# Earlier GLU weight preparation, early GLU products inside the SSM batch loop, and y_feat loads of the last two batches shared between two DMA queues

A Trainium2 kernel in raw Bass, reviewed for correctness before it was run.

## The reference

~~~python
import math
import jax, jax.numpy as jnp
from jax import lax
import numpy as np
D_MODEL = 1024
BATCH = 1
SEQ = 512
DEPTH = 2
CHUNK = 64
N_META = 16
SSM_GROUP = 16
SSM_GROUPS = D_MODEL // SSM_GROUP
SSM_STATE = 64
SSM_DT_MIN = 1e-3
SSM_DT_MAX = 1e-1
N_HEADS = 16
N_KV_HEADS = 4
HEAD_DIM = 64
Q_PER_KV = N_HEADS // N_KV_HEADS
WINDOW = 128
WINDOW_CHUNKS = WINDOW // CHUNK
QKV_DIM = (N_HEADS + 2 * N_KV_HEADS) * HEAD_DIM
D_FF = -(-8 * D_MODEL // (3 * 256)) * 256
RMS_EPS = 1e-5
NEG_INF = -1e30
kernel_name = "interleaved_s5_swa_sink_hybrid"
def rms_norm(x, g):
    xf = x.astype(jnp.float32)
    y = xf * lax.rsqrt(jnp.mean(xf * xf, axis=-1, keepdims=True) + RMS_EPS)
    return y.astype(x.dtype) * g
def swiglu_ffn(h, w_gate, w_up, w_down):
    return (jax.nn.silu(h @ w_gate) * (h @ w_up)) @ w_down
def _linear_recurrence_combine(left, right):
    a_l, b_l = left
    a_r, b_r = right
    return (a_l * a_r, a_r * b_l + b_r)
def s5_mixer(h, lam_re, lam_im, log_dt, b_re, b_im, c_re, c_im, d_skip, w_glu_a, w_glu_b):
    bsz, length, _ = h.shape
    u = h.astype(jnp.float32).reshape(bsz, length, SSM_GROUPS, SSM_GROUP)
    lam = lax.complex(jnp.minimum(lam_re.astype(jnp.float32), -1e-4),
                      lam_im.astype(jnp.float32))
    dt = jnp.exp(log_dt.astype(jnp.float32))[:, None]
    lam_bar = jnp.exp(lam * dt)
    b_mat = lax.complex(b_re.astype(jnp.float32), b_im.astype(jnp.float32))
    b_bar = ((lam_bar - 1.0) / lam)[..., None] * b_mat
    c_mat = lax.complex(c_re.astype(jnp.float32), c_im.astype(jnp.float32))
    bu = jnp.einsum('blgp,gnp->blgn', u, b_bar)
    a_seq = jnp.broadcast_to(lam_bar[None, None], (1, length, SSM_GROUPS, SSM_STATE))
    _, states = lax.associative_scan(_linear_recurrence_combine, (a_seq, bu), axis=1)
    y = jnp.real(jnp.einsum('blgn,gpn->blgp', states, c_mat))
    y = y + d_skip.astype(jnp.float32).reshape(SSM_GROUPS, SSM_GROUP) * u
    g = jax.nn.gelu(y.reshape(bsz, length, D_MODEL)).astype(h.dtype)
    return (g @ w_glu_a) * jax.nn.sigmoid(g @ w_glu_b)
def _shift_chunks(t, j):
    if j == 0:
        return t
    pad = [(0, 0)] * t.ndim
    pad[1] = (j, 0)
    return jnp.pad(t, pad)[:, :t.shape[1]]
def sink_window_attention(h, w_qkv, b_qkv, sinks, w_o, b_o):
    bsz, length, _ = h.shape
    seq = length - N_META
    n_chunks = seq // CHUNK
    qkv = h @ w_qkv + b_qkv
    q = qkv[..., :N_HEADS * HEAD_DIM].reshape(bsz, length, N_KV_HEADS, Q_PER_KV, HEAD_DIM)
    k = qkv[..., N_HEADS * HEAD_DIM:(N_HEADS + N_KV_HEADS) * HEAD_DIM].reshape(
        bsz, length, N_KV_HEADS, HEAD_DIM)
    v = qkv[..., (N_HEADS + N_KV_HEADS) * HEAD_DIM:].reshape(bsz, length, N_KV_HEADS, HEAD_DIM)
    scale = 1.0 / math.sqrt(HEAD_DIM)
    sink = sinks.astype(jnp.float32).reshape(N_KV_HEADS, Q_PER_KV)
    q_m, k_m, v_m = q[:, :N_META], k[:, :N_META], v[:, :N_META]
    s_mm = jnp.einsum('bqkgd,bmkd->bkgqm', q_m, k_m).astype(jnp.float32) * scale
    sink_mm = jnp.broadcast_to(sink[None, :, :, None, None], s_mm.shape[:-1] + (1,))
    p_mm = jax.nn.softmax(jnp.concatenate([s_mm, sink_mm], axis=-1), axis=-1)[..., :-1]
    out_m = jnp.einsum('bkgqm,bmkd->bqkgd', p_mm.astype(v.dtype), v_m)
    out_m = out_m.reshape(bsz, N_META, N_HEADS * HEAD_DIM)
    q_r = q[:, N_META:].reshape(bsz, n_chunks, CHUNK, N_KV_HEADS, Q_PER_KV, HEAD_DIM)
    k_r = k[:, N_META:].reshape(bsz, n_chunks, CHUNK, N_KV_HEADS, HEAD_DIM)
    v_r = v[:, N_META:].reshape(bsz, n_chunks, CHUNK, N_KV_HEADS, HEAD_DIM)
    shifts = list(range(WINDOW_CHUNKS - 1, -1, -1))
    k_band = jnp.concatenate([_shift_chunks(k_r, j) for j in shifts], axis=2)
    v_band = jnp.concatenate([_shift_chunks(v_r, j) for j in shifts], axis=2)
    band_shift = jnp.repeat(jnp.array(shifts, dtype=jnp.int32), CHUNK)
    band_valid = (jnp.arange(n_chunks, dtype=jnp.int32)[:, None] - band_shift[None, :]) >= 0
    s_meta = jnp.einsum('bcqkgd,bmkd->bckgqm', q_r, k_m).astype(jnp.float32) * scale
    s_band = jnp.einsum('bcqkgd,bcskd->bckgqs', q_r, k_band).astype(jnp.float32) * scale
    s_band = jnp.where(band_valid[None, :, None, None, None, :], s_band, NEG_INF)
    sink_r = jnp.broadcast_to(sink[None, None, :, :, None, None], s_meta.shape[:-1] + (1,))
    p = jax.nn.softmax(jnp.concatenate([s_meta, s_band, sink_r], axis=-1), axis=-1)
    p_meta = p[..., :N_META].astype(v.dtype)
    p_band = p[..., N_META:-1].astype(v.dtype)
    out_r = (jnp.einsum('bckgqm,bmkd->bcqkgd', p_meta, v_m)
             + jnp.einsum('bckgqs,bcskd->bcqkgd', p_band, v_band))
    out_r = out_r.reshape(bsz, seq, N_HEADS * HEAD_DIM)
    out = jnp.concatenate([out_m, out_r], axis=1)
    return out @ w_o + b_o
def setup_inputs(seed: int = 0) -> dict:
    key = jax.random.key(seed)
    ks = jax.random.split(key, 24)
    n_ssm = (DEPTH + 1) // 2
    n_att = DEPTH // 2
    f32 = jnp.float32
    nrm = lambda k, shape, s: jax.random.normal(k, shape, f32) * s
    n_idx = jnp.arange(SSM_STATE, dtype=f32)
    return {
        "x": nrm(ks[0], (BATCH, SEQ, D_MODEL), 1.0),
        "meta_tokens": nrm(ks[1], (N_META, D_MODEL), 1.0),
        "ln_mix": 1.0 + nrm(ks[2], (DEPTH, D_MODEL), 0.02),
        "ln_ffn": 1.0 + nrm(ks[3], (DEPTH, D_MODEL), 0.02),
        "ssm_lam_re": -0.5 + nrm(ks[4], (n_ssm, SSM_GROUPS, SSM_STATE), 0.01),
        "ssm_lam_im": math.pi * n_idx[None, None, :] + nrm(ks[5], (n_ssm, SSM_GROUPS, SSM_STATE), 0.01),
        "ssm_log_dt": jax.random.uniform(ks[6], (n_ssm, SSM_GROUPS), f32,
                                         minval=math.log(SSM_DT_MIN), maxval=math.log(SSM_DT_MAX)),
        "ssm_b_re": nrm(ks[7], (n_ssm, SSM_GROUPS, SSM_STATE, SSM_GROUP), (2 * SSM_GROUP) ** -0.5),
        "ssm_b_im": nrm(ks[8], (n_ssm, SSM_GROUPS, SSM_STATE, SSM_GROUP), (2 * SSM_GROUP) ** -0.5),
        "ssm_c_re": nrm(ks[9], (n_ssm, SSM_GROUPS, SSM_GROUP, SSM_STATE), SSM_STATE ** -0.5),
        "ssm_c_im": nrm(ks[10], (n_ssm, SSM_GROUPS, SSM_GROUP, SSM_STATE), SSM_STATE ** -0.5),
        "ssm_d": nrm(ks[11], (n_ssm, D_MODEL), 1.0),
        "ssm_w_glu_a": nrm(ks[12], (n_ssm, D_MODEL, D_MODEL), D_MODEL ** -0.5),
        "ssm_w_glu_b": nrm(ks[13], (n_ssm, D_MODEL, D_MODEL), D_MODEL ** -0.5),
        "attn_w_qkv": nrm(ks[14], (n_att, D_MODEL, QKV_DIM), D_MODEL ** -0.5),
        "attn_b_qkv": nrm(ks[15], (n_att, QKV_DIM), 0.02),
        "attn_sinks": nrm(ks[16], (n_att, N_HEADS), 0.5),
        "attn_w_o": nrm(ks[17], (n_att, N_HEADS * HEAD_DIM, D_MODEL), (N_HEADS * HEAD_DIM) ** -0.5),
        "attn_b_o": nrm(ks[18], (n_att, D_MODEL), 0.02),
        "ffn_w_gate": nrm(ks[19], (DEPTH, D_MODEL, D_FF), D_MODEL ** -0.5),
        "ffn_w_up": nrm(ks[20], (DEPTH, D_MODEL, D_FF), D_MODEL ** -0.5),
        "ffn_w_down": nrm(ks[21], (DEPTH, D_FF, D_MODEL), D_FF ** -0.5),
        "ln_f": 1.0 + nrm(ks[22], (D_MODEL,), 0.02),
    }
def reference(x, meta_tokens, ln_mix, ln_ffn, ssm_lam_re, ssm_lam_im, ssm_log_dt,
              ssm_b_re, ssm_b_im, ssm_c_re, ssm_c_im, ssm_d, ssm_w_glu_a, ssm_w_glu_b,
              attn_w_qkv, attn_b_qkv, attn_sinks, attn_w_o, attn_b_o,
              ffn_w_gate, ffn_w_up, ffn_w_down, ln_f):
    bsz = x.shape[0]
    meta = jnp.broadcast_to(meta_tokens.astype(x.dtype)[None], (bsz, N_META, D_MODEL))
    h_res = jnp.concatenate([meta, x], axis=1)
    for i in range(DEPTH):
        j = i // 2
        h = rms_norm(h_res, ln_mix[i])
        if i % 2 == 0:
            mix = s5_mixer(h, ssm_lam_re[j], ssm_lam_im[j], ssm_log_dt[j],
                           ssm_b_re[j], ssm_b_im[j], ssm_c_re[j], ssm_c_im[j],
                           ssm_d[j], ssm_w_glu_a[j], ssm_w_glu_b[j])
        else:
            mix = sink_window_attention(h, attn_w_qkv[j], attn_b_qkv[j], attn_sinks[j],
                                        attn_w_o[j], attn_b_o[j])
        h_res = h_res + mix
        h_res = h_res + swiglu_ffn(rms_norm(h_res, ln_ffn[i]),
                                   ffn_w_gate[i], ffn_w_up[i], ffn_w_down[i])
    out = rms_norm(h_res, ln_f)
    return out[:, N_META:]
_drawn_inputs = setup_inputs
def setup_inputs(seed=0):
    import zlib
    import numpy as np
    out = dict(_drawn_inputs(seed))
    spreads = {}
    factors = {'ln_mix': 5.061,
     'ln_ffn': 2.93,
     'ssm_lam_re': 64.0,
     'attn_b_qkv': 2.863,
     'attn_sinks': 64.0,
     'attn_b_o': 19.821,
     'ln_f': 7.964}
    for name, (base, spread) in spreads.items():
        noise = np.random.default_rng([zlib.crc32(name.encode()), seed]).standard_normal(out[name].shape)
        drawn = base * np.exp(spread * noise) if base else spread * noise
        out[name] = __import__('jax').numpy.asarray(drawn.astype(out[name].dtype))
    for name, factor in factors.items():
        out[name] = (out[name] * factor).astype(out[name].dtype)
    return out
~~~

## The kernel before

This version passed the check below.

Parts that the change does not touch are left out, as marked.

~~~python
import math
from contextlib import ExitStack
import concourse.bass as bass
from concourse import mybir
F32 = mybir.dt.float32
F32R = mybir.dt.float32r
ALU = mybir.AluOpType
ACT = mybir.ActivationFunctionType
AX_X = mybir.AxisListType.X
P = 128
D = 1024
KB = D // P
SEQ, META = 512, 16
L = SEQ + META
HALF = L // 2
EPS = 1e-5
GROUPS, GROUP, STATE = 64, 16, 64
T = P // GROUP
C = L // T
CS = C - 1
PAIRS = GROUPS // 2
BATCHES = 8
TA = 8
PB = PAIRS // BATCHES
GB = 2 * PB
LOG2E = 1.0 / math.log(2.0)
ROUND = 1.5 * 2.0 ** 23
TWO_PI_HIGH = 6.28125
TWO_PI_LOW = 2 * math.pi - TWO_PI_HIGH
PI_BELOW = 3.1415925
LAM_NAMES = ("lam_bar_re", "lam_bar_im", "w_re", "w_im", "decay", "turn_re", "turn_im")
HEADS, KV_HEADS, HD = 16, 4, 64
CHUNK = 64
QB = 2 * CHUNK
BLOCKS = SEQ // QB
BAND = 2 * CHUNK
WIN = META + BAND
WINDOWS = SEQ // CHUNK - 1
HALVES = ((0, 0), (0, 1), (1, 0), (1, 1))
ROWS = 32
STEPS = KV_HEADS * BLOCKS
GLU_EARLY = 6
FIRST_QUERIES = 3
QUERY_STEPS = 2 * (KB - FIRST_QUERIES)
WO_STEPS = {QUERY_STEPS + i: (i % 2, 2 * (i // 2)) for i in range(STEPS - QUERY_STEPS)}
WO_EARLY = 2 * (len(WO_STEPS) // 2)
SCALE = 1.0 / math.sqrt(HD)
FF = -(-8 * D // (3 * 256)) * 256
FB = FF // P
DOWN_TILES = ((0, 6), (6, 6), (12, 5), (17, 5))
QUAD_GLU, N_GLU = 0, 4
QUAD_UP = (4, 28)
N_UP = FB // 2
QUAD_DOWN = (QUAD_UP[0] + N_UP, QUAD_UP[1] + N_UP)
N_DOWN = 4
QUAD_KV = QUAD_DOWN[0] + 2 * N_DOWN
QUAD_Q = QUAD_KV + 1
QUAD_WO = QUAD_Q + 2
assert QUAD_WO + 2 == QUAD_UP[1]
VEC = {"ln_ffn0": 0, "ln_mix1": 8, "ln_ffn1": 16, "ln_f": 24, "b_o": 32, "b_qkv": 40}
VECS = 52
STREAM_LINE, STREAM_SHIFT = 512, 256
FIRST = 256
def trunk(nc, x, meta_tokens, ln_mix, ln_ffn, lam_re, lam_im, log_dt, b_re, b_im, c_re, c_im,
          ssm_d, w_glu_a, w_glu_b, w_qkv, b_qkv, sinks, w_o, b_o, w_gate, w_up, w_down, ln_f, out):
    ctx = ExitStack()
    with ctx:
        def sb(name, shape, dt=F32, scope=ctx, align=32):
            return scope.enter_context(nc.sbuf_tensor(name, shape, dt, align_bytes=align))
        def streamed(name, shape, scope=ctx):
            sb(name + "_shift", [P, STREAM_SHIFT // 4], scope=scope, align=STREAM_LINE)
            return sb(name, shape, F32R, scope=scope)
        def sem(name):
            return ctx.enter_context(nc.semaphore(name))
        residual = sb("residual", [P, KB, L])
        raw = sb("raw", [P, 2, KB, 2 * P])
        powers = ExitStack()
        powr = sb("powr", [P, 2, T + 1, PAIRS], scope=powers)
        pow_t = sb("pow_t", [P, 2, 4, PAIRS], scope=powers)
        fine = sb("fine", [P, 2, PAIRS, TA + 1], scope=powers)
        powers.close()
        w_high = sb("w_high", [P, 2, KB, P], F32R, align=STREAM_LINE)
        skip = ExitStack()
        d_diag = sb("d_diag", [2 * GROUP, PAIRS, GROUP], scope=skip)
        skip.close()
        w_low = sb("w_low", [P, 2, KB, P], F32R, align=STREAM_LINE)
        diag_mask = sb("diag_mask", [2 * GROUP, GROUP])
        ident = sb("ident", [P, P])
        ones = sb("ones", [P, P])
        neg_half = sb("neg_half", [P, 8])
        vecs_row = sb("vecs_row", [VECS, P])
        vecs = sb("vecs", [P, VECS])
        q_bias = sb("q_bias", [P, KB])
        sink_row = sb("sink_row", [P, HEADS])
        mean_sq = sb("mean_sq", [P, 8])
        rstd = sb("rstd", [P, 8])
        banks = ctx.enter_context(nc.psum_tensor("banks", [P, 8, 512], F32))
        y_dram = nc.dram_tensor("y_dram", (BATCHES, T, GROUP, GB, C), F32, kind="Internal").ap()
        k_dram = nc.dram_tensor("k_dram", (BATCHES, PB, 2, GROUP, 2 * T - 1, GROUP), F32, kind="Internal").ap()
        early = ExitStack()
        row = {k: sb("row_" + k, [PAIRS, P], scope=early) for k in ("lam_re", "lam_im", "decay_arg", "angle")}
        cols_in = sb("cols_in", [P, 4, PAIRS], scope=early)
        col = {k: sb("col_" + k, [P, PAIRS], scope=early) for k in (
            "turns", "abs_angle", "sin", "cos", "mag", "t0", "t1", "t2", "t3", "lr1")}
        two = sb("two", [P, PAIRS], scope=early)
# ... lines 106 to 124 left out
        after_mixer = ExitStack()
        glu_high = streamed("glu_high", [P, KB, L], scope=after_mixer)
        glu_low = streamed("glu_low", [P, KB, L], scope=after_mixer)
        s5 = ExitStack()
        loaded = ExitStack()
# ... lines 130 to 135 left out
        k_lag = sb("k_lag", [P, 2, T, GROUP], scope=s5)
        k_toep = sb("k_toep", [P, 2, GB, P], scope=s5)
        turn = sb("turn", [P, 2, PB, 2, CS], scope=s5)
        turn_t = sb("turn_t", [P, PB, 2, TA, TA], scope=s5)
# ... lines 140 to 144 left out
        state = sb("state", [P, 2, 2, PB, CS], scope=s5)
        y_act = sb("y_act", [P, 2, GB, C], scope=s5)
        y_feat = sb("y_feat", [P, 2, T, C], scope=s5)
        inj_T = sb("inj_T", [P, PB, 2, P], scope=s5)
        u_state = sb("u_state", [P, GROUPS, C], scope=s5)
# ... lines 150 to 218 left out
        turn_ready, read_ready = sem("turn_ready"), sem("read_ready")
        v_ready, k_ready, k_copied, zeros_made = sem("v_ready"), sem("k_ready"), sem("k_copied"), sem("zeros_made")
        d_ready, state_ready, y_ready, gelu_ready, y_placed, y_stored, bbar_placed = sem("d_ready"), sem("state_ready"), sem("y_ready"), sem("gelu_ready"), sem("y_placed"), sem("y_stored"), sem("bbar_placed")
        gt_rounded, gt_split, pairs_cleared = sem("gt_rounded"), sem("gt_split"), sem("pairs_cleared")
        fine_ready, powers_ready, k_stored, zeros_stored = sem("fine_ready"), sem("powers_ready"), sem("k_stored"), sem("zeros_stored")
        kv_scaled, kv_ready, pads_cleared, v_tr, v_rows_ready = sem("kv_scaled"), sem("kv_ready"), sem("pads_cleared"), sem("v_tr"), sem("v_rows_ready")
# ... lines 225 to 263 left out
        def _(sp):
            def load_tile(quad, tile, src, rows=KB, wait=True):
                if wait:
                    sp.wait_ge(w_split, 4 * quad + 2 * tile - 2)
                sp.dma_start(raw[:, tile, 0:rows, :], src).then_inc(raw_loaded[tile], 16)
# ... lines 269 to 299 left out
            gain_v = ln_mix[0:1].rearrange("o (r j q) -> o j r q", j=2, q=GROUP)
            for j in range(2):
                sp.dma_start(gain_nat[j * STATE:(j + 1) * STATE], gain_v[:, j].to_broadcast([STATE, PAIRS, GROUP])).then_inc(gain_loaded, 16)
            for j in range(2):
                sp.dma_start(gain_diag[j * GROUP:(j + 1) * GROUP], gain_v[:, j].to_broadcast([GROUP, PAIRS, GROUP])).then_inc(consts_loaded, 16)
                sp.dma_start(d_diag[j * GROUP:(j + 1) * GROUP],
                             ssm_d.rearrange("o (r j q) -> o j r q", j=2, q=GROUP)[:, j].to_broadcast([GROUP, PAIRS, GROUP])).then_inc(consts_loaded, 16)
            sp.dma_start(sink_row[:], sinks[0:1, :].to_broadcast([P, HEADS])).then_inc(consts_loaded, 16)
            for name, v, n in (("ln_ffn0", ln_ffn[0], KB), ("ln_mix1", ln_mix[1], KB), ("ln_ffn1", ln_ffn[1], KB),
                               ("ln_f", ln_f, KB), ("b_o", b_o[0], KB), ("b_qkv", b_qkv[0], 12)):
                sp.dma_start(vecs_row[VEC[name]:VEC[name] + n, :], v.rearrange("(k p) -> k p", p=P)).then_inc(consts_loaded, 16)
            for i in range(N_GLU):
                if i == 1:
                    sp.wait_ge(zeros_made, 1)
                    sp.dma_start(k_dram.rearrange("b r j q t c -> (b r j q) (t c)")[:, 0:(T - 1) * GROUP].rearrange("(p m) n -> p m n", p=P),
                                 k_toep[:, 0, 0:BATCHES, 0:(T - 1) * GROUP]).then_inc(zeros_stored, 16)
                    place_lags(0)
                    for b in range(BATCHES):
                        if b + 1 < BATCHES:
                            place_lags(b + 1)
                if i == 1:
                    b = BATCHES - 1
                    sp.wait_ge(y_stored, 16 * BATCHES)
                    sp.wait_ge(gt_split, b - 1)
                    for g in range(GB // 2, GB):
                        sp.dma_start(y_feat[g * GROUP:(g + 1) * GROUP, b % 2],
                                     y_dram[b, :, :, g, :].rearrange("s q c -> q s c")).then_inc(y_placed, 16)
                load_tile(i, 0, by_rows(w_glu_b[0])[:, :, 2 * P * i:2 * P * (i + 1)], wait=i > 0)
                load_tile(i, 1, by_rows(w_glu_a[0])[:, :, 2 * P * i:2 * P * (i + 1)], wait=i > 0)
            def load_ffn(layer):
                with sp.Fori(0, N_UP, 1) as i:
                    load_tile(QUAD_UP[layer] + i, 0, by_rows(w_gate[layer])[:, :, bass.ds(i * (2 * P), 2 * P)])
                    load_tile(QUAD_UP[layer] + i, 1, by_rows(w_up[layer])[:, :, bass.ds(i * (2 * P), 2 * P)])
                with sp.Fori(0, N_DOWN, 1) as i:
                    for t, (k0, nk) in enumerate(DOWN_TILES):
                        load_tile(QUAD_DOWN[layer] + 2 * i + t // 2, t % 2,
                                  by_rows(w_down[layer])[:, k0:k0 + nk, bass.ds(i * (2 * P), 2 * P)], rows=nk)
            load_ffn(0)
            qkv = by_rows(w_qkv[0])
            load_tile(QUAD_KV, 0, qkv[:, :, HEADS * HD:HEADS * HD + 2 * P])
            load_tile(QUAD_KV, 1, qkv[:, :, HEADS * HD + 2 * P:HEADS * HD + 4 * P])
            for kv in range(2):
                load_tile(QUAD_Q, kv, qkv[:, :, 2 * P * kv:2 * P * (kv + 1)])
            sp.wait_ge(kv_ready, 2)
            sp.dma_start(k_t[0:HD, :, 1, :], k_t[HD:P, :, 0, :]).then_inc(keys_swapped, 16)
            sp.dma_start(k_t[HD:P, :, 1, :], k_t[0:HD, :, 0, :]).then_inc(keys_swapped, 16)
            for kv in range(2, KV_HEADS):
                load_tile(QUAD_Q + kv // 2, kv % 2, qkv[:, :, 2 * P * kv:2 * P * (kv + 1)])
# ... lines 348 to 356 left out
        def _(pool):
# ... lines 358 to 382 left out
            def turns(b):
# ... lines 384 to 386 left out
                if b >= 1:
                    pool.wait_ge(turn_ready, b)
                shape = [P, GB, TA, TA]
                grid = turn[:, b % 2].rearrange("p r i c -> p (r i) c")[:, :, 0:TA * TA]
                cross = turn_t[:].rearrange("p r i a f -> p (r i) a f")
# ... lines 392 to 396 left out
            def reads(b):
                pr = slice(b * PB, (b + 1) * PB)
                if b >= 3:
                    pool.wait_ge(y_ready, b - 2)
                shape = [P, GB, T, GROUP]
                table = read[:, b % 3].rearrange("p r i t q -> p (r i) t q")[:, :, 1:, :]
                cross = read_t[:].rearrange("p r i t q -> p (r i) t q")
# ... lines 404 to 455 left out
        def _(act):
            def round_weights(quad, off, wait=True):
                quad, off = quad + off // 4, off % 4
                slot, j = off // 2, off % 2
                act.wait_ge(raw_loaded[slot], 16 * (quad + 1))
                if wait:
                    act.wait_ge(w_used, 4 * quad + off - 1)
                nc.scalar.copy(w_high[:, j], raw[:, slot, :, j * P:(j + 1) * P]).then_inc(w_rounded, 1)
# ... lines 464 to 521 left out
            def read_starts(b):
# ... lines 523 to 525 left out
                nc.scalar.copy(read[:, b % 3].rearrange("p r i t q -> p (r i) t q")[:, :, 0, :],
                               c_pair[:, pr].rearrange("p r i q -> p (r i) q")).then_inc(starts_ready, 1)
            def lags(b):
                act.wait_ge(k_ready, b + 1)
                if b >= 2:
                    act.wait_ge(k_stored, 16 * (b - 1))
                nc.scalar.copy(k_lag[:, b % 2].rearrange("p t c -> p (t c)"), banks[:, 4, 0:P]).then_inc(k_copied, 1)
            def gelu(b):
                act.wait_ge(y_ready, b + 1)
                if b >= 2:
                    act.wait_ge(y_stored, 16 * (b - 1))
                nc.scalar.activation(y_act[:, b % 2].rearrange("p (r j) c -> p j r c", j=2),
                                     banks[:, 6:8, 0:4 * C].rearrange("p j (r c) -> p j r c", r=PB),
                                     ACT.Gelu_apprx_tanh).then_inc(gelu_ready, 1)
            def store_outputs(b):
                act.wait_ge(gelu_ready, b + 1)
                nc.scalar.dma_start(y_dram[b].rearrange("s q g c -> (s q) (g c)"),
                                    y_act[:, b % 2].rearrange("p g c -> p (g c)")).then_inc(y_stored, 16)
            def load_outputs(b):
                act.wait_ge(y_stored, 16 * (b + 1))
                if b >= 2:
                    act.wait_ge(gt_split, b - 1)
                for g in range(GB if b < BATCHES - 1 else GB // 2):
                    nc.scalar.dma_start(y_feat[g * GROUP:(g + 1) * GROUP, b % 2],
                                        y_dram[b, :, :, g, :].rearrange("s q c -> q s c")).then_inc(y_placed, 16)
            def round_input(b):
                act.wait_ge(y_placed, 16 * GB * (b + 1))
                nc.scalar.copy(glu_high[:, b], y_feat[:, b % 2].rearrange("p s c -> p (s c)")).then_inc(gt_rounded, 1)
            read_starts(0)
            read_starts(1)
            front(0)
            lags(0)
            side(0)
            front(1)
            side(1)
            for b in range(BATCHES):
                if b + 2 < BATCHES:
                    read_starts(b + 2)
                if b + 1 < BATCHES:
                    lags(b + 1)
                if b >= 1:
                    load_outputs(b - 1)
                if b + 2 < BATCHES:
                    side(b + 2)
                    front(b + 2)
                if b >= 1:
                    round_input(b - 1)
                if b == BATCHES - 2:
                    round_weights(QUAD_GLU, 0, wait=False)
                    round_weights(QUAD_GLU, 1, wait=False)
                gelu(b)
                store_outputs(b)
            load_outputs(BATCHES - 1)
            round_input(BATCHES - 1)
            def updated(k, m, n, gain):
                act.wait_ge(added, k + 1)
                act.wait_ge(sq_added, k)
                a, e = (0, L) if n == L else (META, L)
                if gain != "ln_f":
                    x_m = rows(x1_high, m, 0, SEQ) if gain == "ln_ffn1" else rows(x_high, m, a, e)
                    nc.scalar.mul(x_m, rows(residual, m, a, e), gain_of(gain, m)).then_inc(x_rounded, 1)
                nc.scalar.activation(square[:, a:e], rows(residual, m, a, e), ACT.Square).then_inc(squared, 1)
            def gated(quad, it, func, n):
                for j in range(2):
                    act.wait_ge(w_used, 4 * quad + j + 1)
                    if it > 0:
                        act.wait_ge(up_taken, 2 * it - 1 + j)
                    nc.scalar.activation(tokens_of(gate[:, j], n), bank_view(2 * j, n), func).then_inc(gate_ready, 1)
                    round_weights(quad, 2 + j)
                for j in range(2):
                    round_weights(quad, 4 + j)
            for i in range(N_GLU):
                gated(QUAD_GLU + i, i, ACT.Sigmoid, L)
                for j in range(2):
                    updated(2 * i + j, 2 * i + j, L, "ln_ffn0")
# ... lines 601 to 603 left out
            def feed_forward(layer, n, it0, adds0, index, gain):
                a, e = (0, L) if n == L else (META, L)
                def up(i, first=False):
                    quad = QUAD_UP[layer] + i
                    for j in range(2):
                        round_weights(quad, 2 + j)
                        if first and j == 0:
                            spread_norm(index, n)
                        act.wait_ge(pre_ready, 2 * i + (2 * N_UP * layer + j + 1))
                        nc.scalar.activation(gate[:, j, a:e], gate[:, j, a:e], ACT.Silu).then_inc(gate_ready, 1)
                    for j in range(2):
                        round_weights(quad, 4 + j)
                        act.wait_ge(up_taken, 2 * i + (2 * it0 + j + 1))
                        nc.scalar.copy(layer_rows(a_high, a1_high, 2 * i + j, n), prod[:, j, a:e]).then_inc(a_rounded, 1)
                def down(i, last):
                    quad = QUAD_DOWN[layer] + 2 * i
                    for off in range(6):
                        round_weights(quad, 2 + off)
                    for j in range(2):
                        if not last:
                            round_weights(quad, 8 + j)
                        updated(2 * i + (adds0 + j), 2 * i + j, n, gain)
                up(0, first=True)
                with act.Fori(1, N_UP, 1) as i:
                    up(i)
                if layer == 0:
                    with act.Fori(0, N_DOWN, 1) as i:
                        down(i, False)
                else:
                    with act.Fori(0, N_DOWN - 1, 1) as i:
                        down(i, False)
                    down(N_DOWN - 1, True)
            feed_forward(0, L, N_GLU, KB, 0, "ln_mix1")
            for off in range(4):
                round_weights(QUAD_KV, 2 + off)
                if off == 0:
                    spread_norm(1, L)
# ... lines 641 to 669 left out
            for i in range(2):
                round_weights(QUAD_Q, 2 + i)
                query_block(i)
            act.wait_ge(v_tr, 1)
# ... lines 674 to 678 left out
            ins.then_inc(v_rows_ready, 1)
            round_weights(QUAD_Q, 4)
            query_block(2)
            for s in range(STEPS + 2):
# ... lines 683 to 701 left out
        def _(dve):
# ... lines 703 to 706 left out
            def step(ins):
                mark(ins)
                dve.wait_ge(dve_step, steps[0])
            def split_weights(quad, off):
                quad, off = quad + off // 4, off % 4
                slot, j = off // 2, off % 2
# ... lines 713 to 715 left out
            TT, TS, STT = nc.vector.tensor_tensor, nc.vector.tensor_scalar, nc.vector.scalar_tensor_tensor
# ... lines 717 to 858 left out
            nc.vector.memset(decay_row[:], 0.0).then_inc(rows_cleared, 1)
            flat = lambda ap: ap.rearrange("p r c -> p (r c)")
            def split_input(b):
                dve.wait_ge(gt_rounded, b + 1)
                TT(glu_low[:, b], y_feat[:, b % 2].rearrange("p s c -> p (s c)"), glu_high[:, b], ALU.subtract).then_inc(gt_split, 1)
            make_injection(1)
            for b in range(BATCHES):
                pr = slice(b * PB, (b + 1) * PB)
                tr, ti = (turn[:, b % 2, :, i].unsqueeze(1).to_broadcast([P, 2, PB, CS]) for i in range(2))
                v, cross, out = state_banks(), zt[:].rearrange("p i r c -> p i (r c)"), state[:, b % 2].rearrange("p i r c -> p i (r c)")
                v4 = v.rearrange("p i (r c) -> p i r c", c=CS)
                dve.wait_ge(turn_ready, b + 1)
                dve.wait_ge(side_ready, b + 1)
                dve.wait_ge(v_ready, b + 1)
                TT(zt[:], v4, ti, ALU.mult)
                step(TT(v4, v4, tr, ALU.mult))
                TT(v[:, 0], v[:, 0], cross[:, 1], ALU.add)
                step(TT(v[:, 1], v[:, 1], cross[:, 0], ALU.subtract))
                for i in range(2):
                    ins = nc.vector.tensor_tensor_scan(v[:, i], flat(decay_row[:, b % 2]), v[:, i], 0.0, ALU.mult, ALU.add)
                step(ins)
                TT(zt[:], v4, ti, ALU.mult)
                step(TT(v4, v4, tr, ALU.mult))
                if b >= 2:
                    dve.wait_ge(y_ready, b - 1)
                TT(out[:, 0], v[:, 0], cross[:, 1], ALU.subtract)
                TT(out[:, 1], v[:, 1], cross[:, 0], ALU.add).then_inc(state_ready, 1)
                if b + 2 < BATCHES:
                    make_injection(b + 2)
                if 2 <= b < BATCHES - 1:
                    split_input(b - 2)
            dve.wait_ge(k_ready, BATCHES)
            split_weights(QUAD_GLU, 0)
            split_input(BATCHES - 3)
            split_weights(QUAD_GLU, 1)
            split_input(BATCHES - 2)
            split_input(BATCHES - 1)
            dve.wait_ge(read_ready, BATCHES)
            step(nc.vector.memset(sq_sum[:], 0.0))
            def updated(k, m, n, gain):
                a, e = (0, L) if n == L else (META, L)
                if gain != "ln_f":
                    dve.wait_ge(x_rounded, k + 1)
                    high, low = (x1_high, x1_low) if gain == "ln_ffn1" else (x_high, x_low)
                    x0, x1 = (0, SEQ) if gain == "ln_ffn1" else (a, e)
                    STT(rows(low, m, x0, x1), rows(residual, m, a, e), gain_of(gain, m), rows(high, m, x0, x1),
                        ALU.mult, ALU.subtract).then_inc(x_split, 1)
                else:
                    dve.wait_ge(added, k + 1)
                    TS(rows(scaled, m, a, e), rows(residual, m, a, e), gain_of(gain, m), None, ALU.mult).then_inc(scaled_ready, 1)
                dve.wait_ge(squared, k + 1)
                TT(sq_sum[:, a:e], sq_sum[:, a:e], square[:, a:e], ALU.add).then_inc(sq_added, 1)
            for i in range(N_GLU):
                quad = QUAD_GLU + i
                for j in range(2):
                    split_weights(quad, 2 + j)
                for j in range(2):
                    dve.wait_ge(w_used, 4 * quad + 2 + j + 1)
# ... lines 917 to 920 left out
                    TT(res, res, prod[:, j].rearrange("p (s c) -> p s c", s=T), ALU.add).then_inc(added, 1)
                    split_weights(quad, 4 + j)
                for j in range(2):
                    updated(2 * i + j, 2 * i + j, L, "ln_ffn0")
# ... lines 925 to 935 left out
            def feed_forward(layer, n, it0, adds0, index, gain):
                a, e = (0, L) if n == L else (META, L)
                def up(i, first=False):
                    quad = QUAD_UP[layer] + i
                    for j in range(2):
                        if first and j == 0:
                            split_weights(quad, 2)
                            dve.wait_ge(rstd_copied, index + 1)
                        dve.wait_ge(w_used, 4 * quad + (j + 1))
                        TT(tokens_of(gate[:, j], n), bank_view(2 * j, n), tokens_of(rstd_row[:], n), ALU.mult).then_inc(pre_ready, 1)
                        if not (first and j == 0):
                            split_weights(quad, 2 + j)
                    for j in range(2):
                        dve.wait_ge(w_used, 4 * quad + (2 + j + 1))
                        dve.wait_ge(gate_scaled, 2 * i + (2 * N_UP * layer + j + 1))
                        TT(tokens_of(prod[:, j], n), bank_view(4 + 2 * j, n), tokens_of(gate[:, j], n), ALU.mult).then_inc(up_taken, 1)
                        split_weights(quad, 4 + j)
                        dve.wait_ge(a_rounded, 2 * i + (2 * N_UP * layer + j + 1))
                        TT(layer_rows(a_low, a1_low, 2 * i + j, n), prod[:, j, a:e], layer_rows(a_high, a1_high, 2 * i + j, n),
                           ALU.subtract).then_inc(a_split, 1)
                def down(i, last):
                    quad = QUAD_DOWN[layer] + 2 * i
                    for off in range(6):
                        split_weights(quad, 2 + off)
                    for j in range(2):
                        dve.wait_ge(w_used, 4 * quad + (6 + j + 1))
                        r_m = rows(residual, 2 * i + j)
                        TT(tokens_of(r_m, n), tokens_of(r_m, n), bank_view(2 * j, n), ALU.add).then_inc(added, 1)
                        if not last:
                            split_weights(quad, 8 + j)
                        updated(2 * i + (adds0 + j), 2 * i + j, n, gain)
                up(0, first=True)
                with dve.Fori(1, N_UP, 1) as i:
                    up(i)
                if layer == 0:
                    with dve.Fori(0, N_DOWN, 1) as i:
                        down(i, False)
                else:
                    with dve.Fori(0, N_DOWN - 1, 1) as i:
                        down(i, False)
                    down(N_DOWN - 1, True)
            norm(0, L)
# ... lines 978 to 982 left out
            for off in range(4):
                split_weights(QUAD_KV, 2 + off)
                if off == 0:
                    dve.wait_ge(rstd_copied, 2)
# ... lines 987 to 1054 left out
        def _(pe):
            def product(quad, off, first_k, nk, xh, xl, bank, n, start=True, stop=True, each=None, w_k=0, used=True):
                quad, off = quad + off // 4, off % 4
                j = off % 2
# ... lines 1059 to 1113 left out
            def injection(b, h):
# ... lines 1115 to 1119 left out
                for r_ in range(h * PB // 2, (h + 1) * PB // 2):
                    for i in range(2):
                        n = 2 * r_ + i
                        o = banks[:, n // 4, (n % 4) * P:(n % 4 + 1) * P]
                        nc.tensor.matmul(o, inj[:, r_, i].rearrange("p t q -> p (t q)"), ident[:], start=True, stop=False)
                        ins = nc.tensor.matmul(o, inj_t[:, r_, 1 - i].rearrange("p t q -> p (t q)"), (ident if i else neg_ident)[:],
                                               start=False, stop=True)
                ins.then_inc(inj_tr, 1)
            def additions(b):
# ... lines 1129 to 1132 left out
                for r_ in range(PB):
                    for j in range(2):
                        for i in range(2):
                            ins = nc.tensor.matmul(banks[j * STATE:(j + 1) * STATE, 2 + i, r_ * CS:(r_ + 1) * CS],
                                                   inj_T[:, r_, i, j * STATE:(j + 1) * STATE],
                                                   u_state[:, b * GB + 2 * r_ + j, 0:CS], start=True, stop=True)
                ins.then_inc(v_ready, 1)
            def lags(b):
                pe.wait_ge(read_ready, b + 1)
                if b == 0:
# ... lines 1143 to 1150 left out
                for i in range(2):
# ... lines 1152 to 1155 left out
                    if i == 0:
                        for r_ in range(PB):
                            nc.tensor.matmul(lag_rows(r_)[:, 0:GROUP], ident[0:2 * GROUP, 0:2 * GROUP], d_diag[:, b * PB + r_, :],
                                             start=False, stop=False)
                ins.then_inc(k_ready, 1)
            def outputs(b, pairs):
                if 0 in pairs:
                    pe.wait_ge(toep_placed, 16 * T * (b + 1))
                    pe.wait_ge(state_ready, b + 1)
                    if b >= 1:
                        pe.wait_ge(gelu_ready, b)
                for r_ in pairs:
                    c0 = r_ * C
                    for j in range(2):
                        nc.tensor.matmul(banks[:, 6 + j, c0:c0 + C], k_toep[:, b % 2, 2 * r_ + j, :],
                                         u_state[:, b * GB + 2 * r_ + j, :], start=True, stop=False)
                    for i in range(2):
                        for j in range(2):
                            hs = slice(j * STATE, (j + 1) * STATE)
                            ins = nc.tensor.matmul(banks[:, 6 + j, c0 + 1:c0 + C],
                                                   read[hs, b % 3, r_, i, 1:T + 1].rearrange("p t q -> p (t q)"),
                                                   state[hs, b % 2, i, r_, :], start=False, stop=i == 1)
                if PB - 1 in pairs:
                    ins.then_inc(y_ready, 1)
            def early_glu(off):
                product(QUAD_GLU, off, 0, GLU_EARLY, glu_high, glu_low, 2 * off, L, stop=False, used=False,
                        each=lambda k: pe.wait_ge(gt_split, k + 1))
            for b in range(2):
                for h in range(2):
                    injection(b, h)
                if b == 0:
                    lags(0)
                    additions(0)
            for b in range(BATCHES):
                if b + 1 < BATCHES:
                    additions(b + 1)
                if b + 2 < BATCHES:
                    lags(b + 1)
                if b + 2 < BATCHES:
                    injection(b + 2, 0)
                outputs(b, (0, 1))
                if b + 2 < BATCHES:
                    injection(b + 2, 1)
                outputs(b, (2, 3))
                if b + 2 == BATCHES - 1:
                    lags(BATCHES - 1)
            early_glu(0)
            early_glu(1)
            for k in range(GLU_EARLY, KB):
                pe.wait_ge(gt_split, k + 1)
                for off in range(2):
                    product(QUAD_GLU, off, 0, 1, glu_high, glu_low, 2 * off, L, start=False, stop=k == KB - 1,
                            w_k=k, used=k == KB - 1)
            for i in range(N_GLU):
                for off in range(4):
                    if i > 0:
                        pe.wait_ge(gate_ready if off < 2 else up_taken, 2 * i + (off % 2 - 1))
                    elif off < 2:
                        continue
                    elif off == 3:
                        pe.wait_ge(gelu_ready, BATCHES)
                    product(QUAD_GLU + i, off, 0, KB, glu_high, glu_low, 2 * off, L)
            def mean(index, n):
                tt, nt, c0 = norm_tiles(n)
                pe.wait_ge(sq_added, KB * (index + 1))
                for t in range(nt):
                    ins = nc.tensor.matmul(banks[0:tt, 3 if index == 3 else 7, t:t + 1], sq_sum[:, c0 + t * tt:c0 + (t + 1) * tt], ones[:, 0:1],
                                           start=True, stop=True)
                ins.then_inc(mean_summed, 1)
# ... lines 1225 to 1231 left out
            def first_quad(quad, index, n, bank_free, up_free, x=(x_high, x_low)):
                for off in range(4):
# ... lines 1234 to 1237 left out
                    if off >= 2 and up_free is not None:
                        pe.wait_ge(up_taken, up_free + off - 2)
                    product(quad, off, 0, KB, *x, 2 * off, n,
                            each=(lambda k: pe.wait_ge(x_split, KB * index + k + 1)) if off == 0 else None)
                    if off == 0:
                        mean(index, n)
                    if off == 1:
                        spread(index, n)
            def feed_forward(layer, n, it0, adds0, index, bank_free):
# ... lines 1247 to 1249 left out
                with pe.Fori(1, N_UP, 1) as i:
                    for off in range(4):
                        if off < 2:
                            pe.wait_ge(pre_ready, 2 * i + (2 * N_UP * layer + off - 1))
                        else:
                            pe.wait_ge(up_taken, 2 * i + (2 * it0 + off % 2 - 1))
                        product(QUAD_UP[layer] + i, off, 0, KB, *x, 2 * off, n)
                def down(i):
                    q = QUAD_DOWN[layer] + 2 * i
                    for off in range(8):
                        k0, nk = DOWN_TILES[off // 2]
                        if off < 2:
                            pe.wait_ge(added, 2 * i + (adds0 - 1 + off))
                        if off == 2:
                            pe.wait_ge(a_split, 2 * N_UP * (layer + 1))
                        product(q, off, k0, nk, *acts, 2 * (off % 2), n, start=off < 2, stop=off >= 6)
                pe.wait_ge(pre_ready, 2 * N_UP * (layer + 1))
                pe.wait_ge(a_split, 2 * N_UP * (layer + 1) - 2)
# ... lines 1268 to 1271 left out
            def query_block(i, half=None):
# ... lines 1273 to 1277 left out
                n = KB if half is None else KB // 2
                product(QUAD_Q, i, 0, n, x_high, x_low, i % 2, SEQ, start=half != 1, stop=half != 0,
                        w_k=KB // 2 if half == 1 else 0, used=half != 0)
            def scores(s):
                kv, b = s // BLOCKS, s % BLOCKS
# ... lines 1283 to 1343 left out
            for s in range(STEPS + 2):
# ... lines 1345 to 1352 left out
                if s in WO_STEPS:
                    m, k0 = WO_STEPS[s]
                    if k0 == 0:
                        pe.wait_ge(q_scaled, KB - 1 + m)
                    pe.wait_ge(o_split, (k0 // 2 + 1) * BLOCKS)
                    product(QUAD_WO, m, 0, 2, o_high, o_low, m, SEQ, start=k0 == 0, stop=False, w_k=k0, used=False)
            pe.wait_ge(o_split, STEPS)
# ... lines 1360 to 1378 left out
_INS = ["x", "meta_tokens", "ln_mix", "ln_ffn", "ssm_lam_re", "ssm_lam_im", "ssm_log_dt", "ssm_b_re", "ssm_b_im",
        "ssm_c_re", "ssm_c_im", "ssm_d", "ssm_w_glu_a", "ssm_w_glu_b", "attn_w_qkv", "attn_b_qkv", "attn_sinks",
        "attn_w_o", "attn_b_o", "ffn_w_gate", "ffn_w_up", "ffn_w_down", "ln_f"]
def kernel(**inputs):
# ... lines 1383 to 1388 left out
    for name in _INS:
        a = _np.ascontiguousarray(inputs[name])
        arrays[f"in_{name}"] = a
        args.append(nc.dram_tensor(f"in_{name}", a.shape, _mybir.dt.from_np(a.dtype), kind="ExternalInput").ap())
    args.append(nc.dram_tensor("out", (1, SEQ, D), F32, kind="ExternalOutput").ap())
# ... lines 1394 to 1397 left out
~~~

## The change

The change shortens the hand-over from the S5 mixer to its GLU. The first GLU weight blocks are rounded and split while the last SSM batches still run, with `d_diag` moved under the second half of `w_low` so that the first half is free sooner. PE starts accumulating GLU products for finished feature blocks between the output matmuls. ACT issues gelu and the store ahead of rounding, and half of the `y_feat` loads for batches 6 and 7 go to the SP queue.

~~~diff
--- before.py
+++ after.py
@@ -80,8 +80,9 @@
         fine = sb("fine", [P, 2, PAIRS, TA + 1], scope=powers)
         powers.close()
         w_high = sb("w_high", [P, 2, KB, P], F32R, align=STREAM_LINE)
         skip = ExitStack()
+        sb("w_low_first", [P, KB, P], scope=skip, align=STREAM_LINE)
         d_diag = sb("d_diag", [2 * GROUP, PAIRS, GROUP], scope=skip)
         skip.close()
         w_low = sb("w_low", [P, 2, KB, P], F32R, align=STREAM_LINE)
         diag_mask = sb("diag_mask", [2 * GROUP, GROUP])
@@ -317,14 +318,14 @@
                     for b in range(BATCHES):
                         if b + 1 < BATCHES:
                             place_lags(b + 1)
                 if i == 1:
-                    b = BATCHES - 1
-                    sp.wait_ge(y_stored, 16 * BATCHES)
-                    sp.wait_ge(gt_split, b - 1)
-                    for g in range(GB // 2, GB):
-                        sp.dma_start(y_feat[g * GROUP:(g + 1) * GROUP, b % 2],
-                                     y_dram[b, :, :, g, :].rearrange("s q c -> q s c")).then_inc(y_placed, 16)
+                    for b in range(BATCHES - 2, BATCHES):
+                        sp.wait_ge(y_stored, 16 * (b + 1))
+                        sp.wait_ge(gt_split, b - 1)
+                        for g in range(GB // 2, GB):
+                            sp.dma_start(y_feat[g * GROUP:(g + 1) * GROUP, b % 2],
+                                         y_dram[b, :, :, g, :].rearrange("s q c -> q s c")).then_inc(y_placed, 16)
                 load_tile(i, 0, by_rows(w_glu_b[0])[:, :, 2 * P * i:2 * P * (i + 1)], wait=i > 0)
                 load_tile(i, 1, by_rows(w_glu_a[0])[:, :, 2 * P * i:2 * P * (i + 1)], wait=i > 0)
             def load_ffn(layer):
                 with sp.Fori(0, N_UP, 1) as i:
@@ -544,9 +545,9 @@
             def load_outputs(b):
                 act.wait_ge(y_stored, 16 * (b + 1))
                 if b >= 2:
                     act.wait_ge(gt_split, b - 1)
-                for g in range(GB if b < BATCHES - 1 else GB // 2):
+                for g in range(GB if b < BATCHES - 2 else GB // 2):
                     nc.scalar.dma_start(y_feat[g * GROUP:(g + 1) * GROUP, b % 2],
                                         y_dram[b, :, :, g, :].rearrange("s q c -> q s c")).then_inc(y_placed, 16)
             def round_input(b):
                 act.wait_ge(y_placed, 16 * GB * (b + 1))
@@ -557,26 +558,32 @@
             lags(0)
             side(0)
             front(1)
             side(1)
-            for b in range(BATCHES):
+            for b in range(BATCHES - 1):
+                if b >= 1:
+                    gelu(b - 1)
+                    store_outputs(b - 1)
                 if b + 2 < BATCHES:
                     read_starts(b + 2)
-                if b + 1 < BATCHES:
                     lags(b + 1)
+                else:
+                    round_weights(QUAD_GLU, 1, wait=False)
+                if b >= 2:
+                    round_input(b - 2)
                 if b >= 1:
                     load_outputs(b - 1)
                 if b + 2 < BATCHES:
                     side(b + 2)
                     front(b + 2)
-                if b >= 1:
-                    round_input(b - 1)
-                if b == BATCHES - 2:
+                if b + 2 == BATCHES - 1:
+                    lags(BATCHES - 1)
                     round_weights(QUAD_GLU, 0, wait=False)
-                    round_weights(QUAD_GLU, 1, wait=False)
+            for b in range(BATCHES - 2, BATCHES):
                 gelu(b)
                 store_outputs(b)
-            load_outputs(BATCHES - 1)
+                round_input(b - 1)
+                load_outputs(b)
             round_input(BATCHES - 1)
             def updated(k, m, n, gain):
                 act.wait_ge(added, k + 1)
                 act.wait_ge(sq_added, k)
@@ -884,14 +891,16 @@
                 TT(out[:, 0], v[:, 0], cross[:, 1], ALU.subtract)
                 TT(out[:, 1], v[:, 1], cross[:, 0], ALU.add).then_inc(state_ready, 1)
                 if b + 2 < BATCHES:
                     make_injection(b + 2)
+                if b == BATCHES - 2:
+                    dve.wait_ge(k_ready, BATCHES)
+                    split_weights(QUAD_GLU, 1)
                 if 2 <= b < BATCHES - 1:
                     split_input(b - 2)
-            dve.wait_ge(k_ready, BATCHES)
-            split_weights(QUAD_GLU, 0)
+                if b == BATCHES - 3:
+                    split_weights(QUAD_GLU, 0)
             split_input(BATCHES - 3)
-            split_weights(QUAD_GLU, 1)
             split_input(BATCHES - 2)
             split_input(BATCHES - 1)
             dve.wait_ge(read_ready, BATCHES)
             step(nc.vector.memset(sq_sum[:], 0.0))
@@ -1176,11 +1185,11 @@
                                                    read[hs, b % 3, r_, i, 1:T + 1].rearrange("p t q -> p (t q)"),
                                                    state[hs, b % 2, i, r_, :], start=False, stop=i == 1)
                 if PB - 1 in pairs:
                     ins.then_inc(y_ready, 1)
-            def early_glu(off):
-                product(QUAD_GLU, off, 0, GLU_EARLY, glu_high, glu_low, 2 * off, L, stop=False, used=False,
-                        each=lambda k: pe.wait_ge(gt_split, k + 1))
+            def early_glu(off, k0, k1):
+                product(QUAD_GLU, off, 0, k1 - k0, glu_high, glu_low, 2 * off, L, start=k0 == 0, stop=False, used=False,
+                        w_k=k0, each=lambda k: pe.wait_ge(gt_split, k + 1))
             for b in range(2):
                 for h in range(2):
                     injection(b, h)
                 if b == 0:
@@ -1195,13 +1204,19 @@
                     injection(b + 2, 0)
                 outputs(b, (0, 1))
                 if b + 2 < BATCHES:
                     injection(b + 2, 1)
-                outputs(b, (2, 3))
                 if b + 2 == BATCHES - 1:
                     lags(BATCHES - 1)
-            early_glu(0)
-            early_glu(1)
+                if b == BATCHES - 2:
+                    early_glu(0, 0, 2)
+                if b == BATCHES - 1:
+                    early_glu(0, 3, 4)
+                outputs(b, (2, 3))
+                if b == BATCHES - 2:
+                    early_glu(0, 2, 3)
+            early_glu(0, 4, GLU_EARLY)
+            early_glu(1, 0, GLU_EARLY)
             for k in range(GLU_EARLY, KB):
                 pe.wait_ge(gt_split, k + 1)
                 for off in range(2):
                     product(QUAD_GLU, off, 0, 1, glu_high, glu_low, 2 * off, L, start=False, stop=k == KB - 1,
~~~

## The check

The check is the build for the chip, then a run in the instruction-level simulator with its race detector on. The run must end, and the outputs must be finite and agree with the reference within bounds. The ways it can end:

A. it passes
B. a data race: two accesses to the same memory (SBUF, PSUM or DRAM) that nothing orders, a PSUM bank conflict among them
C. a semaphore race: a wait that different increments can meet, or an increment or clear that is not ordered with a wait and can change what the wait sees
D. deadlock or hang: instructions wait on each other for ever, whether the build finds the cycle, the simulator stops, or the run times out
E. NaN or inf turns up in an output or on the way
F. wrong values: finite, but they differ from the reference by more than the check allows
G. a read of memory that was never written or still holds another tile's data, or an access out of bounds
H. the build refuses the kernel: no space, an operand or instruction that the hardware rules do not allow, or a check of the builder such as low-precision accumulation
I. the chip stops the program with an error

## The review, before the run

**`w_low` over `d_diag`.** `w_low_first` is 8·128·4 = 4096 bytes, exactly `w_low[:, 0]`, so `d_diag` (2048 bytes) now lies under `w_low[:, 1]`. Split 0 no longer touches it. Split 1 follows `dve.wait_ge(k_ready, BATCHES)`, after the last `lags` that reads `d_diag`. Safe.

**`w_high` over `powr`/`pow_t`/`fine`.** Round 0 now ends ACT trip 5, after `front(7)` and `lags(7)`. `lags(7)` waits for `k_ready` 8, so PE has seen `read_ready` 8. The old version leaned on these same waits; the dropped `y_ready` 6 said nothing about the tables of batch 7. Pool's hidden order is unchanged. Safe.

**PSUM.** `early_glu(0, …)` uses banks 0 and 1, last written by `injection(7, …)` and evacuated by `front(7)`. `additions(7)`, earlier in PE trip 6, needs the resulting `inj_T`; its wait is hidden. Off 1 uses banks 2 and 3 and stays after `outputs(7)`, hence after `state_ready` 8. Only `k0 == 0` starts the group, and the ranges 0–2, 2–3, 3–4, 4–6 and then 6, 7 cover every k once.

**`each` with `w_k`.** Whether `product` passes an absolute k is hidden. Blocks 0 to 4 are ordered by `state_ready` anyway. Only block 5 depends on the argument.

**Deadlock.**
- PE `lags(7)` now precedes `outputs(5, (2, 3))`. It needs `reads(7)`, which waits for `y_ready` 5, and the copy of batch 6, which ACT makes earlier in trip 5.
- DVE split 0 needs round 0, which needs `lags(7)`. None of these needs DVE trip 6.
- Split 1 needs round 1, which follows `gelu(5)` and `y_ready` 6. That also closes.
- `split_input(4)` needs `round_input(4)`, which follows round 1.

**`y_stored`.** `load_outputs(b)` waits for the full count before the next store is issued, so each threshold has one meaning.

**`y_feat` reuse.** Loads for batch b wait for `gt_split` b−1, so the same-parity slot has been read. Safe.

**`y_placed` deserves the least trust.** It is one cumulative counter. `round_input(b)` waits for `16 * GB * (b + 1)`: 768 for batch 5, 896 for batch 6. The threshold means "batch b landed" only if no later load can increment before that wait passes, or at least none before all loads of batch b have.

Previously SP helped only with batch 7. It was gated by `y_stored` 128, and ACT issued `store_outputs(7)` after `round_input(6)` had passed, so the counter was closed at 896.

The tail on ACT is now `gelu(b)`, `store_outputs(b)`, `round_input(b - 1)`, `load_outputs(b)`. For b = 6:
- ACT has issued eight loads of batch 5 and has not waited for them.
- `store_outputs(6)` goes out and brings `y_stored` to 112.
- SP waits for `y_stored` 112 and `gt_split` 5. The latter means only `split_input(4)`.
- SP then issues four loads of batch 6, worth 64 increments of `y_placed`, while ACT may still be in `round_input(5)` waiting for 768.

Neither SP wait is on `y_placed`, the count that the batch 5 loads raise. `gelu(6)` depends on `y_ready` 7, which does not involve them either. From 640, four loads of batch 5 and four of batch 6 would add up to 768 too. If they could be in flight together, ACT would then read `y_feat[:, 1]` before it is complete.

The same happens for batch 7. SP needs `y_stored` 128 and `gt_split` 6, both possible before `round_input(6)` passes 896, while SP's half of batch 6 is in flight.

The Trainium skill's "DMA: Bandwidth & Descriptors" says completion is not FIFO per issuing engine and that two in-flight DMAs sharing a semaphore can satisfy a wait early. Issuing loads one after another on one queue is therefore no order between their increments. Typical timing probably still gives right values, so the likely report is the ambiguous wait. The change would pass only if the detector treats one queue as FIFO.

Raising SP's gate to `gt_split` ≥ b would close it, as would a semaphore per batch parity.

**Numerics.** The k order within each accumulation is unchanged.

Chances: A 0.18, B 0.09, C 0.65, D 0.03, E 0.01, F 0.02, G 0.01, H 0.01, I 0.00.

Forecast: C.

## The result

The version failed with a semaphore race.

~~~text
SemaphoreRace: SP (I-189) increments semaphore 178:y_placed from 896 to 912 and is not ordered after Activation (I-878)'s wait for it >= 896, which can be met by SP (I-183) (incremented it to 784), Activation (I-868) (incremented it to 800), SP (I-184) (incremented it to 816), Activation (I-869) (incremented it to 832), SP (I-185) (incremented it to 848), Activation (I-870) (incremented it to 864), SP (I-186) (incremented it to 880), Activation (I-871) (incremented it to 896) and also by Activation (I-868) (incremented it to 800), SP (I-184) (incremented it to 816), Activation (I-869) (incremented it to 832), SP (I-185) (incremented it to 848), Activation (I-870) (incremented it to 864), SP (I-186) (incremented it to 880), Activation (I-871) (incremented it to 896) and this update: on hardware the wait may pass after either.
~~~

## The repair

A later version passed the same check. Against the failing version:

~~~diff
--- before.py
+++ after.py
@@ -214,18 +214,19 @@
         vecs_t, vecs_ready, rows_t = sem("vecs_t"), sem("vecs_ready"), sem("rows_t")
         nat_tr, nat_copied, nat_ready = sem("nat_tr"), sem("nat_copied"), sem("nat_ready")
         x_squared, mean_ready0, rstd0 = sem("x_squared"), sem("mean_ready0"), sem("rstd0")
         res_t, res_copied, u_normed, u_tr, u_copied = sem("res_t"), sem("res_copied"), sem("u_normed"), sem("u_tr"), sem("u_copied")
         coarse_ready, rows_cleared, side_ready, starts_ready = sem("coarse_ready"), sem("rows_cleared"), sem("side_ready"), sem("starts_ready")
         inj_ready, inj_tr, inj_copied = sem("inj_ready"), sem("inj_tr"), sem("inj_copied")
         turn_ready, read_ready = sem("turn_ready"), sem("read_ready")
         v_ready, k_ready, k_copied, zeros_made = sem("v_ready"), sem("k_ready"), sem("k_copied"), sem("zeros_made")
         d_ready, state_ready, y_ready, gelu_ready, y_placed, y_stored, bbar_placed = sem("d_ready"), sem("state_ready"), sem("y_ready"), sem("gelu_ready"), sem("y_placed"), sem("y_stored"), sem("bbar_placed")
+        y_halves = [sem("y_half0"), sem("y_half1")]
         gt_rounded, gt_split, pairs_cleared = sem("gt_rounded"), sem("gt_split"), sem("pairs_cleared")
         fine_ready, powers_ready, k_stored, zeros_stored = sem("fine_ready"), sem("powers_ready"), sem("k_stored"), sem("zeros_stored")
         kv_scaled, kv_ready, pads_cleared, v_tr, v_rows_ready = sem("kv_scaled"), sem("kv_ready"), sem("pads_cleared"), sem("v_tr"), sem("v_rows_ready")
         q_scaled, q_ready, scores_ready, shifted, prob_ready = sem("q_scaled"), sem("q_ready"), sem("scores_ready"), sem("shifted"), sem("prob_ready")
         prob_scaled, prob_tr, prob_t_ready = sem("prob_scaled"), sem("prob_tr"), sem("prob_t_ready")
         o_ready, o_rounded, o_split = sem("o_ready"), sem("o_rounded"), sem("o_split")
         scaled_ready, out_tr, out_left, out_right = sem("scaled_ready"), sem("out_tr"), sem("out_left"), sem("out_right")
         block = ctx.enter_context(nc.Block())
         def power_view():
@@ -318,19 +319,19 @@
                     for b in range(BATCHES):
                         if b + 1 < BATCHES:
                             place_lags(b + 1)
                 if i == 1:
                     for b in range(BATCHES - 2, BATCHES):
                         sp.wait_ge(y_stored, 16 * (b + 1))
                         sp.wait_ge(gt_split, b - 1)
                         for g in range(GB // 2, GB):
                             sp.dma_start(y_feat[g * GROUP:(g + 1) * GROUP, b % 2],
-                                         y_dram[b, :, :, g, :].rearrange("s q c -> q s c")).then_inc(y_placed, 16)
+                                         y_dram[b, :, :, g, :].rearrange("s q c -> q s c")).then_inc(y_halves[b % 2], 16)
                 load_tile(i, 0, by_rows(w_glu_b[0])[:, :, 2 * P * i:2 * P * (i + 1)], wait=i > 0)
                 load_tile(i, 1, by_rows(w_glu_a[0])[:, :, 2 * P * i:2 * P * (i + 1)], wait=i > 0)
             def load_ffn(layer):
                 with sp.Fori(0, N_UP, 1) as i:
                     load_tile(QUAD_UP[layer] + i, 0, by_rows(w_gate[layer])[:, :, bass.ds(i * (2 * P), 2 * P)])
                     load_tile(QUAD_UP[layer] + i, 1, by_rows(w_up[layer])[:, :, bass.ds(i * (2 * P), 2 * P)])
                 with sp.Fori(0, N_DOWN, 1) as i:
                     for t, (k0, nk) in enumerate(DOWN_TILES):
                         load_tile(QUAD_DOWN[layer] + 2 * i + t // 2, t % 2,
@@ -544,19 +545,21 @@
                                     y_act[:, b % 2].rearrange("p g c -> p (g c)")).then_inc(y_stored, 16)
             def load_outputs(b):
                 act.wait_ge(y_stored, 16 * (b + 1))
                 if b >= 2:
                     act.wait_ge(gt_split, b - 1)
                 for g in range(GB if b < BATCHES - 2 else GB // 2):
                     nc.scalar.dma_start(y_feat[g * GROUP:(g + 1) * GROUP, b % 2],
                                         y_dram[b, :, :, g, :].rearrange("s q c -> q s c")).then_inc(y_placed, 16)
             def round_input(b):
-                act.wait_ge(y_placed, 16 * GB * (b + 1))
+                act.wait_ge(y_placed, 16 * (GB * (b + 1) - GB // 2 * max(0, b + 3 - BATCHES)))
+                if b >= BATCHES - 2:
+                    act.wait_ge(y_halves[b % 2], 16 * GB // 2)
                 nc.scalar.copy(glu_high[:, b], y_feat[:, b % 2].rearrange("p s c -> p (s c)")).then_inc(gt_rounded, 1)
             read_starts(0)
             read_starts(1)
             front(0)
             lags(0)
             side(0)
             front(1)
             side(1)
             for b in range(BATCHES - 1):
~~~

## Which parts matter

Each of these was run through the same check:

- only the part of the repair at lines 223 to 223 (from `gt_rounded, gt_split, pairs_cleared = sem("gt_rounded"), sem("gt_split`) of the failing version: failed with a semaphore race, as before
- the repair without its part at lines 327 to 327 (from `y_dram[b, :, :, g, :].rearrange("s q c -> q s c")).then_inc(y_placed, `) of the failing version: failed with a semaphore race ("SemaphoreRace: Activation (I-878) waits for semaphore $178 y_placed >= 832, which can be met by SP (I-183) (incremented it to 784), Activation (I-868) (incremented it to 800), SP (I-184) (incremented it to 816), Activation (I-869) (incremented it to 832) and also by SP (I-185) (incremented it to 848), Activation (I-870) (incremented it to 864), SP (I-186) (incremented it to 880), Activation (I-871) (incremented it to 896): on hardware the wait may pass after either.")
- the repair without its part at lines 553 to 553 (from `act.wait_ge(y_placed, 16 * GB * (b + 1))`) of the failing version: deadlocked ("DeadlockException: Deadlock detected! / simulate(): machine quiescent with 10 timeline(s) still parked — deadlock: /   core 0 I-196: parked on SemWait { wait: SyncWait { sync_type: semaphore, id: 117, ant_name: Some("w_split"), wait_mode: sem_ge_imm, wait_value: Some(4), wait_reg: None }, receive_overhead_ns: 0 }")

## Why

`y_placed` is one running count, raised by 16 for every load into `y_feat`. `round_input(b)` reads it through `act.wait_ge(y_placed, 16 * GB * (b + 1))`. With `GB` = 8 a batch is worth 128, so batches 0 to 5 make 768 and batch 6 ends at 896. That wait is a sound signal for batch 6 only if no batch 7 load can add to the count before all eight batch 6 loads have.

The version before kept it so. SP loaded half of batch 7 only, behind `sp.wait_ge(y_stored, 16 * BATCHES)`. ACT issued `store_outputs(7)`, which supplies that count, after `round_input(6)` in its own program.

Two edits broke this.
- The new ACT tail is `gelu(b)`, `store_outputs(b)`, `round_input(b - 1)`, `load_outputs(b)`, so `store_outputs(7)` is issued before the wait for 896.
- SP's loop `for b in range(BATCHES - 2, BATCHES):` gives half of batch 6 to SP. Batch 6 is then loaded from two queues, and SP goes on to batch 7.

SP's other gate for batch 7, `sp.wait_ge(gt_split, b - 1)`, asks for 6. That is `split_input(5)`, which says nothing about `round_input(6)`.

The message follows. From 768, SP I-183 to I-186 and ACT I-868 to I-871 are the eight loads of batch 6, bringing 784 to 896. After SP's four loads come two waits and then the first batch 7 load, I-189, which makes 912. The second set in the message leaves out I-183 and adds I-189: seven loads of batch 6 plus one of batch 7 are also 8 × 16 = 128. I-183 is the `g` = 4 load, partitions 64 to 79 of `y_feat[:, 0]`. In the simulated order all eight came first; the check objects that nothing forces this.

The repair is a cure. SP's loads now raise `y_halves[b % 2]`, a separate semaphore for batch 6 and for batch 7, and `round_input` waits for 64 on it. `y_placed` is raised by ACT alone, with thresholds 768, 832 and 896. ACT issues `load_outputs(b)` only after `round_input(b - 1)` has passed, so no later load can stand in for an earlier one. The gates, the load split and the ACT order are unchanged, so those need not have been undone.

The part runs show that the pieces belong together.
- The declaration alone adds unused semaphores and leaves the same race.
- Without the SP line, SP still raises `y_placed`. The wait for 832 can be met by different sets of four among the eight loads, two of which the message lists, and a race is reported again.
- Without the new waits, `round_input(6)` still asks for 896 while ACT alone brings 832. On ACT it stands before `load_outputs(7)`, whose loads would bring the remaining 64, so it waits for them for ever. The `w_split` wait printed there is a consequence.

The evidence does not settle why I-183's own increment past 768 was not reported against `round_input(5)`. By the semaphores shown it is not ordered after that wait either. It also does not show whether the ACT reorder alone, with SP loading only batch 7, would have been reported. Raising SP's gate to `gt_split` ≥ `b` would by the code also close both batches; not run.

The `w_low_first` overlap, the early weight splits and the `early_glu` pieces stayed in the version that passed.

## On a chip

Yes, it could do harm. The Trainium skill's "DMA: Bandwidth & Descriptors" says the DMA engines of a transfer finish independently and that two in-flight DMAs sharing a semaphore can satisfy a wait early, so ACT could round `y_feat[:, 0]` with some batch 6 rows still old. No chip run is shown, so how often the timing would allow it is open.

## The review in hindsight

The review was right in letter and cause. The deciding step was to treat `y_placed` as a cumulative counter and ask for each threshold whether "no later load can increment before that wait passes", then to compare the old ACT order, which closed the count at 896, with the new tail.

It worked out batch 5 against batch 6 in numbers and gave batch 7 two sentences: "The same happens for batch 7." The tool reported that second pair, the wait for 896. Its message begins with I-183 raising the count to 784, so the first pair was not what stopped the run. The two cases differ: batch 5 is loaded wholly from ACT, on the queue that then carries `store_outputs(6)`, while batch 6 is spread over ACT and SP. Working out the 896 case would have named the reported loads.

Of its two remedies, a semaphore per batch parity is close to the repair that passed, which uses it for SP's halves only; the raised gate was not run.

## What to carry to other kernels

When loads that share one cumulative semaphore are moved to a second queue, or a store that gates them is moved ahead of a wait, check for every threshold that no later load can add to the count before all the loads that the threshold counts have. A buffer gate on an older batch protects the slot from being overwritten, but does not protect the count. Where a queue's share of one batch can be in flight beside its share of the next, one semaphore per queue has the same fault, so check that too: the repair here gave SP's share one semaphore for each batch. Change the increments and the thresholds together: half of such a repair left a race or deadlocked.
